# A change to a kernel

A Trainium2 kernel in raw Bass. Each change is traced through the code before it is run; then its result is given, and at the end why.

## The inputs

From the reference program:

~~~python
D_MODEL = 1024
BATCH = 1
SEQ = 256
DEPTH = 2
HEAD_DIM = 64
N_RET = 6
N_NSA = 6
N_KV = 2
HPG = N_NSA // N_KV
N_GM = 4
GM_DIM = 64
RET_W = N_RET * HEAD_DIM
NSA_W = N_NSA * HEAD_DIM
GM_W = N_GM * GM_DIM
MIX_W = RET_W + NSA_W + GM_W
RET_CHUNK = 128
CMP_LEN = 32
CMP_STRIDE = 16
SEL_BLOCK = 64
N_SEL = 16
WINDOW = 512
Q_BLOCK = 128
GM_CHUNK = 128
N_BUCKETS = 32
MAX_DISTANCE = 128
ROPE_THETA = 10000.0
D_FF = -(-8 * D_MODEL // (3 * 256)) * 256
SPLIT_SIZES = (RET_W, RET_W, RET_W, RET_W, NSA_W, 3 * 2 * N_KV * HEAD_DIM, 3 * N_NSA, 2 * GM_W)
IN_W = sum(SPLIT_SIZES)
EPS = 1e-6
BIG = 1e9
NEG = -1e30
DEPTH_2 = 1
D_MIX = D_MODEL
GLA_WIDTH = D_MIX // 2
S5_WIDTH = D_MIX - GLA_WIDTH
GLA_HEADS = 4
GLA_DV = GLA_WIDTH // GLA_HEADS
GLA_DK = GLA_DV // 2
GLA_LOWRANK = 16
GLA_TAU = 16.0
GLA_CHUNK = 64
S5_CH = 16
S5_GROUPS = S5_WIDTH // S5_CH
S5_STATE = 64
DT_MIN = 1e-3
DT_MAX = 1e-1
N_EXPERTS = 32
TOP_K = 4
D_FF_2 = D_MODEL
SWIGLU_ALPHA = 1.702
SWIGLU_LIMIT = 7.0
def setup_inputs(seed=0):
    out = dict(first_inputs(seed))
    for name, value in second_inputs(seed + 1).items():
        if name != "x":
            out[name + "_2"] = value
    return out
def setup_inputs(seed=0):
    import zlib
    import numpy as np
    out = dict(_drawn_inputs(seed))
    spreads = {}
    factors = {'nsa_q_gain': 8.0,
     'nsa_k_gain': 8.0,
     'gm_b': 3.543,
     'mix_post_g_2': 3.163,
     'ffn_post_g_2': 4.708,
     'b_alpha_2': 2.954,
     'gla_norm_g_2': 3.2,
     's5_lambda_re_2': 200.0,
     's5_lambda_im_2': 2.74,
     's5_log_dt_2': 2.872,
     's5_b_re_2': 13.504,
     's5_b_im_2': 10.036,
     's5_c_re_2': 3.508,
     's5_c_im_2': 3.536,
     's5_glu_b_2': 8.0,
     'router_b_2': 4.303,
     'exp_b_gu_2': 8.0,
     'exp_b_down_2': 8.0}
    for name, (base, spread) in spreads.items():
        noise = np.random.default_rng([zlib.crc32(name.encode()), seed]).standard_normal(out[name].shape)
        drawn = base * np.exp(spread * noise) if base else spread * noise
        out[name] = __import__('jax').numpy.asarray(drawn.astype(out[name].dtype))
    for name, factor in factors.items():
        out[name] = (out[name] * factor).astype(out[name].dtype)
    return out
~~~

## The kernel

This version passes the check below. Parts that the changes do not touch are left out, as marked.

~~~python
from contextlib import ExitStack
import numpy as np
import concourse.bass as bass
from concourse import mybir
F32 = mybir.dt.float32
I32 = mybir.dt.int32
U32 = mybir.dt.uint32
ALU = mybir.AluOpType
ACT = mybir.ActivationFunctionType
AX_X = mybir.AxisListType.X
P = 128
T, TT = 256, 2
D, KC = 1024, 8
# ... lines 14 to 35 left out
PC_N = 568 + 128
K_ID, K_GAIN, K_FLIP, K_COS, K_SIN, K_DEC, K_TRI = 0, 128, 136, 264, 328, 392, 392 + 6 * 256
K_CM = K_TRI + 128
K_SUT, K_ONE, K_IOTA, K_E32, K_RST, K_SEL, K_GM = (K_CM + 32 + i for i in (0, 128, 256, 384, 416, 672, 800))
K_I32 = K_GM + 128
K_BDK, K_BDV = K_I32 + 32, K_I32 + 38
K_EM = K_BDV + 6
K_ALL = K_EM + 128
N_EXPERTS = 32
SWIGLU_ALPHA, SWIGLU_LIMIT = 1.702, 7.0
TWO_PI = 6.283185307179586
TWO_PI_HI = 6.28125
ROUND = 1.5 * 2 ** 23
Q_MPRE, Q_FPRE, Q_ADB, Q_BAL, Q_LRE, Q_LIM, Q_LDT, Q_D, Q_GLB, Q_WA, Q_WL, Q_RW, Q_C, Q_RB, Q_BD = (
# ... lines 50 to 59 stand in the diff
    k[:, K_ID:K_ID + P] = np.eye(P)
    k[:, K_FLIP:K_FLIP + P] = np.eye(P)[::-1]
# ... lines 62 to 64 left out
    k[:, K_COS:K_COS + 64] = np.cos(ang).reshape(P, 64)
    k[:, K_SIN:K_SIN + 64] = np.sin(ang).reshape(P, 64)
    t = np.arange(T)
    for h in range(NH):
        lg = np.log(1.0 - 2.0 ** (-5.0 - h))
        d = t[None, :] - p[:, None]
        k[:, K_DEC + h * T:K_DEC + (h + 1) * T] = np.where(d >= 0, np.exp(np.maximum(d, 0) * lg), 0.0) * HD ** -0.5
    k[:, K_TRI:K_TRI + P] = p[None, :] >= p[:, None]
    end = 16 * np.arange(NCMP) + 31
    k[:, K_CM:K_CM + 30] = ((np.arange(TT)[None, :, None] * P + p[:, None, None]) >= end).reshape(P, 30)
    k[:, K_SUT:K_SUT + P] = p[:, None] < p[None, :]
    k[:, K_ONE:K_ONE + P] = 1.0
    k[:, K_IOTA:K_IOTA + P] = p % 64
    k[:, K_E32:K_E32 + 32] = np.arange(32)
    k[:, K_RST:K_RST + T] = t % 64 != 0
    k[:, K_SEL:K_SEL + P] = (p % 32 == 0)[:, None]
# ... lines 81 to 87 stand in the diff
    k = np.zeros((WIN_BUCKETS, 1024), np.float32)
    dist = 255 - np.arange(511)
# ... lines 90 to 96 left out
class Link:
# ... lines 98 to 103 left out
    def to(self, ins, sem, value):
        ins.then_inc(sem, 1)
        self.eng.wait_ge(sem, value)
# ... lines 107 to 122 left out
SLOTS, SLOT_TURNS = 10, 5
# ... lines 124 to 155 left out
def counts_before(steps):
    at, out = 0, {}
# ... lines 158 to 161 left out
PE2 = counts_before([("n_t", 2), ("al_p", 1), ("al_m", 1), ("ke_p", 1), ("sc_p", 1), ("dl_p", 1), ("o_p", 1), ("ot_p", 1), ("gl_p", 1),
# ... lines 163 to 166 left out
DVE2 = counts_before([("u_ang", 1), ("u_cs", 1), ("u_cm", 1), ("x_add_0", 1), ("n_y_0", 1), ("x_add_1", 1), ("n_xn_1", 1),
    ("n_hd_1", 4), ("u_ed", 1), ("al_d", 1), ("al_b", 1), ("al_q", 1), ("sc_d", 2), ("st_d", 1), ("go_d", 2), ("s5_d", 1), ("w_x2_0", 2), ("w_x2_1", 2), ("w_h1", 1),
    ("m_ch", 1), ("m_top", 1), ("m_gd", 1), ("m_cnt", 1), ("m_tab", 1), ("r_done", 2)])
def program(nc, a, out, scratch):
    ctx = ExitStack()
    with ctx:
# ... lines 173 to 187 left out
        par = sb("par", [P, PC_N])
        bm = sb("bm", [P, NH, T])
        K = sb("K", [P, K_ALL])
        tmp = sb("tmp", [P, 1536])
        st = sb("st", [P, 256])
# ... lines 193 to 198 left out
        PS = ctx.enter_context(nc.psum_tensor("PS", [P, 8, 512], F32))
        mix = xn
        hTf = hT[:, :, :].rearrange("p k t -> p (k t)")
        ws = ring[:, 4:6, :].rearrange("p s n -> p (s n)")
        mixT = ws[:, 0:2048].rearrange("p (k t) -> p k t", k=KC)
        S = [ws[:, 2048 + 384 * i:2432 + 384 * i] for i in range(4)]
# ... lines 205 to 213 left out
        tbf = tb[:, :, :, :].rearrange("p a b c -> p (a b c)")
        ident = K[:, K_ID:K_ID + P]
# ... lines 216 to 226 left out
        p2 = pf[:, 4096:4096 + Q_N]
        g_ffn = K[:, K_DEC:K_DEC + 1024]
# ... lines 229 to 241 left out
        macc = [tmp[:, 512 + 512 * i:1024 + 512 * i] for i in range(2)]
        vv2 = tmp[:, 0:1024].rearrange("p (t c) -> p t c", t=TT)
        blf = late[:, 13 * T:13 * T + 4 * NCMP * 16]
        cs, mc, s5v, ph = blf[:, 0:8], blf[:, 900:932], blf[:, 300:492], blf[:, 500:516]
        paux = par[:, 0:512]
        og, sgate = xn[:, :, 0:512], xn[:, :, 512:1024]
        sct = [half.rearrange("p (c t) -> p c t", c=4) for half in (par[:, 0:512], pf[:, Q_N + 4096:Q_N + 4608])]
        osq = hTf[:, 1024:2048]
# ... lines 250 to 252 left out
        zt = [K[:, K_DEC:K_DEC + 1024].rearrange("p (a n) -> p a n", a=2), xn[:, :, 512:1024]]
        yq = tTf[:, 1024:2048]
        dtile = [t.rearrange("p (a n) -> p a n", a=2) if len(t.shape) == 2 else t for t in (bmf[:, 0:1024], xn[:, :, 0:512], xn[:, :, 0:512], ssm[:, 0:2, :])]
# ... lines 256 to 270 stand in the diff
        shift_f, gain_f = mc[:, 16:24], mc[:, 24:32]
        mix_i = bmf[:, 416:432].bitcast(U32)
        item_i = bmf[:, 432:544].bitcast(I32)
        def slot_of(r, s):
            at = (6 * r + s) % SLOTS
# ... lines 276 to 282 stand in the diff
            s_ek s_gt s_gh s_sc s_sd s_ex s_sw s_tp s_pt s_pv s_t0 s_e3 s_c1 s_c2 s_c3 s_c4 s_c5 s_c6 s_bv s_c7 s_c8 s_c9 s_c10 s_c11
# ... lines 284 to 290 stand in the diff
        freed = [sem(f"freed{i}") for i in range(RING)]
        block = ctx.enter_context(nc.Block())
        def source(key, l):
# ... lines 294 to 303 left out
            return a["w_down"][l, :, 4 * n * D:(4 * n + m) * D], m * D
# ... lines 305 to 308 left out
        def _(sp):
            sp.dma_start(x[:, 0, :], a["x"][0, 0:P, :]).then_inc(g.s_id, 16)
            for n, (key, l) in enumerate(LOADS):
                if key[0] == "params":
                    sp.wait_ge(g.s_wo, TT * DEPTH)
                    sp.dma_start(p2, a["params_2"]).then_inc(g.r_par, 16)
                    sp.dma_start(ssm.rearrange("p i n -> p (i n)"), a["ssm_matrices"]).then_inc(g.r_ssm, 16)
                    sp.dma_start(g_row, a["ada_b_gates"].broadcast_to([P, 2048])).then_inc(g.r_row, 16)
                    sp.dma_start(post, a["post_gains"].broadcast_to([P, 2048])).then_inc(g.r_row, 16)
# ... lines 318 to 330 left out
                if n == LAYER_RING - 1:
                    sp.wait_ge(g.s_b0, 1)
                    sp.dma_start(scratch, brow).then_inc(g.s_b1, 16)
                    sp.dma_start(K[:, K_FLIP:K_ALL], a["constants"][:, K_FLIP:K_ALL]).then_inc(g.s_k, 16)
# ... lines 335 to 338 left out
            for s in FIRST_ORDER:
                sp.wait_ge(freed[s], USES_BEFORE[s] + 1)
                sp.dma_start(slot_of(0, s), a["exp_w"][0, s]).then_inc(landed[s], 16)
            sp.wait_ge(landed[3], 16 * LOADS_BEFORE[3] + 16)
            sp.dma_start(slot_of(1, 3), a["exp_w"][1, 3]).then_inc(landed[3], 16)
            sp.wait_ge(g.pe2, PE2["gl_p"] + 1)
            sp.wait_ge(landed[0], 16 * LOADS_BEFORE[0] + 16)
            sp.dma_start(slot_of(1, 0), a["exp_w"][1, 0]).then_inc(landed[0], 16)
            sp.wait_ge(g.dve2, DVE2["s5_d"] + 1)
            sp.wait_ge(landed[2], 16 * LOADS_BEFORE[2] + 16)
            sp.dma_start(slot_of(1, 2), a["exp_w"][1, 2]).then_inc(landed[2], 16)
            sp.wait_ge(g.pe2, PE2["m_bd"] + 1)
            sp.wait_ge(g.u_pa, 7)
            sp.wait_ge(g.dve2, DVE2["m_cnt"] + 1)
            sp.wait_ge(landed[1], 16 * LOADS_BEFORE[1] + 16)
            sp.dma_start(slot_of(1, 1), a["exp_w"][1, 1]).then_inc(landed[1], 16)
# ... lines 355 to 357 left out
            for e in range(1, N_EXPERTS):
                before, done = done, items_until(e - 1)
                for s in range(4 if e == 1 else 0, RING):
# ... lines 361 to 363 left out
                    sp.dma_start(slot_of(e % SLOT_TURNS, s), a["exp_w"][e, s]).then_inc(landed[s], 16)
            for t in range(TT):
                sp.wait_ge(g.dve2, DVE2["r_done"] + t + 1)
# ... lines 367 to 369 left out
        def _(act):
            link = Link(act, g.s_act)
            act.dma_start(K[:, 0:K_FLIP], a["constants"][:, 0:K_FLIP]).then_inc(g.s_id, 16)
# ... lines 373 to 381 left out
            for l in range(DEPTH):
                def turned(done, n, t, gain):
                    for c in range(4, 8):
                        ins = nc.scalar.activation(hT[:, c, P * t:P * t + P], PS[:, 5 + 2 * t, P * (c - 4):P * (c - 4) + P], ACT.Copy,
                                                   scale=gain[:, c:c + 1])
# ... lines 387 to 394 left out
                for t in range(TT):
                    act.wait_ge(g.s_xt, TT * l + t + 1)
                    turned(g.s_ha, TT * l, t, (K[:, K_GAIN:K_GAIN + 8], par[:, PC_ATTN:PC_ATTN + 8])[l])
                    if l == 0 and t == 0:
                        act.dma_start(par[:], a["layer_params"][0]).then_inc(g.s_par, 16)
# ... lines 400 to 407 left out
                def keys_turned(br, bank):
                    for gr in range(2):
                        for h2 in range(2):
                            rows = slice(64 * gr, 64 * gr + 64)
                            ins = nc.scalar.activation(tT[64 * h2:64 * h2 + 64, 9 + 2 * br + gr, :], PS[rows, bank, 0:256], ACT.Copy,
                                                       scale=par[rows, PC_KG + 1 + br:PC_KG + 2 + br])
# ... lines 414 to 417 left out
                def exps(p):
                    for i in range(2):
# ... lines 420 to 422 left out
                        link(nc.scalar.activation(s[:, 0:256], s[:, 0:256], ACT.Exp, scale=-1.0, bias=st[:, 64 + 2 * c + 1:64 + 2 * c + 2],
                                                  accum_out=st[:, 96 + 2 * c + 1:96 + 2 * c + 2]))
                        link.to(nc.scalar.activation(s[:, 256:384], s[:, 256:384], ACT.Exp, scale=-1.0, bias=st[:, 64 + 2 * c:64 + 2 * c + 1],
                                                     accum_out=st[:, 96 + 2 * c:96 + 2 * c + 1]), g.s_ex, l * 12 + c + 1)
# ... lines 427 to 489 left out
                if l + 1 < DEPTH:
                    act.dma_start(par[:], a["layer_params"][l + 1]).then_inc(g.s_par, 16)
# ... lines 492 to 520 left out
            def shifted(c, t, bank, col):
                return nc.scalar.activation(hT[:, c, P * t:P * t + P], PS[:, bank, P * (c % 4):P * (c % 4) + P], ACT.Identity,
                                            bias=mc[:, col + c:col + c + 1], scale=mc[:, col + 8 + c:col + 9 + c])
            act.wait_ge(g.pe2, PE2["n_t"] + 1)
# ... lines 525 to 531 left out
            act.wait_ge(g.pe2, PE2["n_t"] + 2)
# ... lines 533 to 543 left out
            act.wait_ge(g.pe2, PE2["al_p"] + 1)
            copied(alr, PS[0:16, 5, 0:256], g.act2, ACT2["al_e"] + 1)
            act.wait_ge(g.pe2, PE2["al_m"] + 1)
# ... lines 547 to 581 left out
            act.wait_ge(g.pe2, PE2["ke_p"] + 1)
            copied(ke.rearrange("p t c -> p (t c)"), PS[:, 0, :], g.act2, ACT2["ke_e"] + 1)
            def gelu_tanh(q0, q1, value):
                act.wait_ge(g.y_g1, value)
# ... lines 586 to 591 left out
            act.wait_ge(g.pe2, PE2["o_p"] + 1)
# ... lines 593 to 597 left out
            act.wait_ge(g.pe2, PE2["ot_p"] + 1)
            link.to(nc.scalar.activation(hT[:, 0:4, :].rearrange("p (b c) t -> p b (c t)", b=2), PS[:, 6:8, :], ACT.Copy, scale=p2[:, Q_GG:Q_GG + 1]),
                    g.act2, ACT2["ot_e"] + 1)
            act.wait_ge(g.pe2, PE2["gl_p"] + 1)
            for q in range(4):
                link.to(nc.scalar.activation(yw[:, 256 * q:256 * q + 256], PS[:, q // 2, 256 * (q % 2):256 * (q % 2) + 256], ACT.Tanh,
                                             scale=0.25, bias=s5v[:, GLB][:, q:q + 1]), g.act2, ACT2["gl_s"] + q + 1)
            act.wait_ge(g.dve2, DVE2["s5_d"] + 1)
            for q in range(4):
                act.dma_start(bgu[32 * q:32 * q + 32, :], a["exp_b_gu"][:, 512 * q:512 * q + 512]).then_inc(g.m_bg, 16)
            def mixed_squares(t, nh):
                act.wait_ge(g.pe2, PE2["w_o"] + 2 * t + nh + 1)
# ... lines 610 to 625 left out
            act.wait_ge(g.pe2, PE2["w_t0"] + 1)
            copied(hT[:, :, 0:P], PS[:, 6:8, :].rearrange("p b (c n) -> p (b c) n", c=4), g.act2, ACT2["w_h0"] + 1)
            act.wait_ge(g.pe2, PE2["w_lc"] + 1)
            copied(lrow, PS[:, 0, 0:32], g.act2, ACT2["w_lc"] + 1)
            act.wait_ge(g.pe2, PE2["w_lr0"] + 1)
            copied(lgT[:, 0, :], PS[:, 2, 0:P], g.act2, ACT2["w_l0"] + 1)
            residual_squares(1)
            act.wait_ge(g.pe2, PE2["w_t1"] + 2)
            copied(hT[:, 4:8, P:2 * P], PS[:, 1, :].rearrange("p (c n) -> p c n", c=4), g.act2, ACT2["w_h1"] + 1)
            act.wait_ge(g.pe2, PE2["w_lr1"] + 1)
            copied(lgT[:, 1, :], PS[:, 3, 0:P], g.act2, ACT2["w_l1"] + 1)
# ... lines 637 to 643 stand in the diff
            items = act.value_load(item_i[0:1, ENDS_AT + 31:ENDS_AT + 32], min_val=N_EXPERTS, max_val=MAX_ITEMS)
            with act.Fori(0, items) as n:
# ... lines 646 to 661 stand in the diff
            def rsqrt(src, n, parts=P, dst=None):
                y, q = st[0:parts, 160:160 + n] if dst is None else dst, st[0:parts, 184:184 + n]
                link(v.tensor_scalar(sti[0:parts, 0:n], src.bitcast(I32), 1, None, ALU.logical_shift_right))
                link(v.tensor_scalar(y.bitcast(I32), sti[0:parts, 0:n], -1.0, 1597463007.0, ALU.mult, ALU.add))
                for _ in range(3):
                    link(v.scalar_tensor_tensor(q, y, -0.5, y, ALU.mult, ALU.mult))
                    link(v.tensor_tensor(q, q, src, ALU.mult))
                    link(v.scalar_tensor_tensor(y, q, 1.5, y, ALU.add, ALU.mult))
                return y
            def mean_eps(n, width, parts=P):
                s = st[0:parts, 208:208 + n]
                link(v.tensor_scalar(s, s, 1.0 / width, EPS, ALU.mult, ALU.add))
                return s
# ... lines 675 to 686 left out
            def modulated(m):
                for i in range(2):
                    n = 2 * m + i
                    slot, use = PLACE[("ada", n), 1]
                    v.wait_ge(landed[slot], 16 * use + 16)
                    if i == 0 and m >= 1:
                        v.wait_ge(g.d_ps, m)
                    wt = ring[:, slot, :].rearrange("p (k n) -> p k n", k=KC)
                    link(v.tensor_scalar(macc[i], wt[:, 0, :], cs[:, 0:1], None, ALU.mult))
                    for k in range(1, KC - 1):
                        link(v.scalar_tensor_tensor(macc[i], wt[:, k, :], cs[:, k:k + 1], macc[i], ALU.mult, ALU.add))
                    ins = v.scalar_tensor_tensor(macc[i], wt[:, KC - 1, :], cs[:, KC - 1:KC], macc[i], ALU.mult, ALU.add)
                    link.to(ins, g.d_acc, n + 1)
                    v.sem_inc(freed[slot], 1)
            def modulation_taken(m):
# ... lines 702 to 709 left out
                at, i = 8 * m, m // 3
# ... lines 711 to 1054 left out
            v.wait_ge(g.pe2, PE2["n_t"] + 2)
# ... lines 1056 to 1085 left out
            def rotated_back(q):
                v.wait_ge(g.u_pa, q + 2)
# ... lines 1088 to 1127 left out
            v.wait_ge(g.u_pa, 1)
            v.wait_ge(g.pe2, PE2["sc_p"] + 1)
# ... lines 1130 to 1132 left out
            v.wait_ge(g.pe2, PE2["dl_p"] + 1)
# ... lines 1134 to 1182 left out
            def ranked(t):
                v.wait_ge(g.pe2, PE2[f"w_ls{t}"] + 1)
# ... lines 1185 to 1195 left out
            v.wait_ge(g.pe2, PE2["w_t1"] + 1)
            link.to(v.tensor_copy(hT[:, 0:4, P:2 * P], PS[:, 0, :].rearrange("p (c n) -> p c n", c=4)), g.dve2, DVE2["w_h1"] + 1)
            def expert_row(ch, e, value):
                ch.to(v.tensor_scalar(esel, K[:, K_EM:K_EM + P], K[:, bass.ds(e + K_I32, 1)], None, ALU.mult), g.m_es, value)
# ... lines 1200 to 1204 left out
            idx = mst[:, 96:112].rearrange("p (t k) -> p t k", t=TT)[:, :, 0:4].unsqueeze(3).broadcast_to([P, TT, 4, 32])
            link(v.tensor_tensor(hot8, K[:, K_E32:K_E32 + 32].unsqueeze(1).unsqueeze(1).broadcast_to([P, TT, 4, 32]), idx, ALU.is_equal))
# ... lines 1207 to 1209 left out
            expert_row(link, 0, 1)
            v.wait_ge(g.pe2, PE2["m_rk"] + 1)
            rk = PS[:, 0, 0:64].rearrange("p (t e) -> p t e", t=TT)
            link(v.scalar_tensor_tensor(rank, rk, 1.0, chosen, ALU.add, ALU.mult))
# ... lines 1214 to 1238 stand in the diff
            v.wait_ge(g.act2, ACT2["m_exp"] + 1)
            top = mst[:, 0:8].rearrange("p (t k) -> p t k", t=TT)
            link(v.tensor_reduce(mst[:, 8:10], top, AX_X, ALU.add))
            link(v.reciprocal(mst[:, 8:10], mst[:, 8:10]))
            link(v.tensor_tensor(top, top, mst[:, 8:10].unsqueeze(2).broadcast_to([P, TT, 4]), ALU.mult))
# ... lines 1244 to 1252 stand in the diff
            link(v.tensor_tensor(tmp[:, 32:63], tmp[:, 32:63], K[:, K_E32 + 1:K_E32 + 32], ALU.add))
            link.to(v.tensor_copy(item_i[:, ENDS_AT:ENDS_AT + 32], tmp[:, 32:64]), g.dve2, DVE2["m_cnt"] + 1)
            modulated(link, 1)
            half = MAX_ITEMS // 2
            below = tmp[:, 512:512 + 32 * half].rearrange("p (j e) -> p j e", j=half)
            for j in (0, half):
                link(v.tensor_tensor(below, tmp[:, 32:64].unsqueeze(1).broadcast_to([P, half, 32]),
                                     K[:, K_IOTA + j:K_IOTA + j + half].unsqueeze(2).broadcast_to([P, half, 32]), ALU.is_le))
                link(v.tensor_reduce(owner[:, j:j + half], below, AX_X, ALU.add))
            link(v.tensor_scalar(owner, owner, float(N_EXPERTS - 1), None, ALU.min))
            link(v.tensor_copy(item_i[:, 0:MAX_ITEMS], owner))
# ... lines 1264 to 1315 stand in the diff
                slot, use = PLACE[key, l]
                pe.wait_ge(landed[slot], 16 * use + 16)
                return ring[:, slot, :]
            def transposes(src, first, done):
                for c in range(KC):
                    for t in range(TT):
                        ins = pe.transpose(PS[:, first + c // 2, 256 * (c % 2) + 128 * t:256 * (c % 2) + 128 * t + 128],
                                           src[:, t, 128 * c:128 * c + 128], ident)
                ins.then_inc(done, 1)
            def turn_x(t, done):
                for c in range(KC):
                    ins = pe.transpose(PS[:, 4 + 2 * t + c // 4, P * (c % 4):P * (c % 4) + P], x[:, t, P * c:P * c + P], ident)
                ins.then_inc(done, 1)
            def summed(m):
                for i in range(2):
                    pe.wait_ge(g.d_acc, 2 * m + i + 1)
                    bank = 4 + 2 * ((m + 1) % 2) + i
                    if m % 3 == 2:
                        ins = pe.matmul(PS[:, bank, :], K[:, K_ONE:K_ONE + P], macc[i], start=True, stop=True)
                    else:
                        for c in range(4):
                            ins = pe.matmul(PS[:, bank, c:c + 1], macc[i][:, P * c:P * c + P], K[:, K_ONE:K_ONE + 1], start=True, stop=True)
                ins.then_inc(g.d_ps, 1)
# ... lines 1339 to 1346 left out
            for l in range(DEPTH):
# ... lines 1348 to 1393 left out
                def turn_queries():
                    pe.wait_ge(g.s_n1, l + 1)
                    for c in range(4):
                        for t in range(TT):
                            bank, o = ((4, 0), (4, 256), (5, 0), (3, 0))[c]
# ... lines 1399 to 1428 left out
                def values(p):
                    pe.wait_ge(g.s_pt, l * 12 + 2 * p + 2)
                    at, vs = [], []
# ... lines 1432 to 1436 left out
                    first = p // 3 == 0 and p % 3 in (0, 2)
                    for i, (rows, bank, o) in enumerate(at):
                        pe.matmul(PS[rows, bank, o:o + 256], vs[i][0], PT[i][:, 0:256], start=first, stop=False, skip_group_check=True)
                    for i, (rows, bank, o) in enumerate(at):
                        pe.matmul(PS[rows, bank, o + 128:o + 256], vs[i][1], PT[i][:, 256:384], start=False, stop=False,
                                  skip_group_check=True).then_inc(g.s_pv, 1)
# ... lines 1443 to 1463 left out
                def compressed_keys():
                    pe.wait_ge(g.s_c6, l + 1)
                    pe.transpose(PS[:, 5, 0:30], kc[0:30, 2, :], ident[0:30, 0:30]).then_inc(g.s_c7, 1)
# ... lines 1467 to 1844 left out
            def logits(t):
                pe.matmul(PS[:, 2 + t, 256:288], lgT[:, t, :], K[:, K_I32:K_I32 + 32], start=True, stop=True).then_inc(g.pe2, 1)
            pe.wait_ge(g.dve2, DVE2["w_x2_0"] + 2)
            turn_residual(0, 6, range(KC))
            pe.wait_ge(g.u_pa, 6)
            for k in range(KC):
                pe.matmul(PS[:, 0, 0:32], K[:, K_ONE:K_ONE + P], rws[:, 32 * k:32 * k + 32], start=k == 0, stop=False)
            pe.matmul(PS[:, 0, 0:32], ident, p2[:, Q_RB:Q_RB + 32], start=False, stop=True).then_inc(g.pe2, 1)
# ... lines 1853 to 1871 left out
            sut, one = K[:, K_SUT:K_SUT + P], K[:, K_ONE:K_ONE + P]
# ... lines 1873 to 1876 left out
            pe.matmul(PS[:, 0, 64:96], one, chosen[:, 1, :], start=False, stop=True).then_inc(g.pe2, 1)
# ... lines 1878 to 1891 stand in the diff
            pe.wait_ge(g.dve2, DVE2["m_gd"] + 1)
            for t in range(TT):
                for j in range(4):
                    ins = pe.matmul(PS[32 * j:32 * j + 32, 1, P * t:P * t + P], gates[:, t, :], ident, start=True, stop=True, skip_group_check=True)
# ... lines 1896 to 1958 stand in the diff
                for r in range(SLOT_TURNS):
                    with pe.Fori(items_until(SLOT_TURNS * m + (r - 1)), items_until(SLOT_TURNS * m + r)) as n:
                        item(n, r)
            for r in range(N_EXPERTS % SLOT_TURNS):
# ... lines 1963 to 1975 stand in the diff
            pool.wait_ge(g.s_k, 16)
            for l in range(DEPTH):
                pool.wait_ge(g.s_par, 16 * l + 16)
                wsp = par[:, PC_WS:PC_WS + 512].rearrange("p (g t) -> p g t", g=4)
                link.to(pool.tensor_tensor(wsp, wsp, K[:, K_TRI:K_TRI + P].unsqueeze(1).broadcast_to([P, 4, P]), ALU.mult), g.s_ws, l + 1)
                cos, sin = (K[:, o:o + 64].rearrange("p (t f) -> p t f", t=TT).unsqueeze(2).broadcast_to([P, TT, 6, 32]) for o in (K_COS, K_SIN))
# ... lines 1982 to 2052 left out
            for slot in range(RING):
                pool.wait_ge(landed[slot], LOADS_BEFORE[slot] * 16 + 16)
                pool.sem_inc(g.m_w, 1)
            pool.wait_ge(g.dve2, DVE2["m_tab"] + 1)
            items = pool.value_load(item_i[0:1, ENDS_AT + 31:ENDS_AT + 32], min_val=N_EXPERTS, max_val=MAX_ITEMS)
            with pool.Fori(1, items) as n:
                e = pool.value_load(item_i[0:1, bass.ds(n, 1)], min_val=0, max_val=N_EXPERTS - 1)
                for slot in range(RING):
                    pool.wait_ge(landed[slot], (e + LOADS_BEFORE[slot]) * 16 + 16)
                    pool.sem_inc(g.m_w, 1)
def layouts(i):
# ... lines 2064 to 2079 left out
    lp[:, :, PC_ATTN:PC_ATTN + 8] = f["attn_norm"].reshape(DEPTH, KC, P).transpose(0, 2, 1)
    lp[:, :, PC_FFN:PC_FFN + 8] = f["ffn_norm"].reshape(DEPTH, KC, P).transpose(0, 2, 1)
    for half in range(2):
        rows = slice(64 * half, 64 * half + 64)
# ... lines 2084 to 2086 left out
        lp[:, rows, PC_PE:PC_PE + 32] = pe.transpose(0, 3, 1, 2).reshape(DEPTH, 64, 32)
    lp[:, :, PC_GB:PC_GB + 4] = f["gm_b"].transpose(0, 2, 1)
    lp[:, :, PC_WS:PC_WS + 512] = f["gm_ws"].transpose(0, 3, 1, 2).reshape(DEPTH, P, 512)
    lp[:, 0:64, PC_W2:PC_W2 + 128] = f["cmp_w2"].transpose(0, 2, 1, 3).reshape(DEPTH, 64, 128)
# ... lines 2091 to 2094 left out
    w2 = f["w_in_2"][0]
    cols = np.concatenate([w2[:, 1552:2064], w2[:, 0:1536]], axis=1)
# ... lines 2097 to 2105 stand in the diff
    a["post_gains"] = np.concatenate([f["mix_post_g_2"], f["ffn_post_g_2"]], axis=1)
    q = np.zeros((P, Q_N), np.float32)
    def column(at, v):
        q[:, at:at + v.size // P] = v.reshape(-1, P).T
# ... lines 2110 to 2120 left out
    q[:, Q_WL:Q_WL + 128] = w2[:, 1536:1552].reshape(KC, P, 16).transpose(1, 0, 2).reshape(P, 128)
# ... lines 2122 to 2124 left out
    q[:, Q_BD:Q_BD + 1024] = np.tile(f["exp_b_down_2"][0], (4, 1))
# ... lines 2126 to 2128 left out
        tile, rows, half = g // 8, 16 * (g % 8), 64 * (g % 2)
# ... lines 2130 to 2142 left out
    scratch = nc.dram_tensor("bias_rows", (NH, 512), F32, kind="Internal").ap()
    program(nc, a, out, scratch)
    return run(nc, [arrays], core_ids=[0]).results[0]["out"]
~~~

## The check

Each version is built for the chip and then run in the instruction-level simulator with its race detector on. The run must end, and the outputs must be finite and agree with the reference within bounds. A version can fail by a data race, a semaphore race, a deadlock, NaN or inf, wrong values, a read of memory that it has not written, or a refusal by the build. The simulator fills memory that was never written with NaN and refuses most reads of bytes that still belong to an earlier tile.

## Change 1, to the kernel above

~~~diff
--- before.py
+++ after.py
@@ -50,10 +50,11 @@
     0, 8, 16, 64, 66, 82, 98, 114, 118, 122, 378, 506, 762, 770, 802)
 Q_GG = 802 + 1024
 Q_N = Q_GG + 2
-ENDS_AT = 64
+ENDS_AT = 66
 DT, MAG, ANG, SIN_, COS_, T1, T2, ABR, ABI, FRE, FIM, GLB = (slice(16 * i, 16 * i + 16) for i in range(12))
-MOE_STEPS = 9
-MAX_ITEMS = N_EXPERTS + 16
+MOE_STEPS = 6
+MAX_ITEMS = N_EXPERTS + 32
+ITEM = 32
 def shape_constants():
     k = np.zeros((P, K_ALL), np.float32)
     p = np.arange(P)
@@ -81,7 +82,7 @@
     k[:, K_GM:K_GM + P] = (p[:, None] <= p[None, :]) & (p[:, None] // 64 == p[None, :] // 64)
     k[:, K_BDK:K_BDK + 6] = (p // 64)[:, None] == (np.arange(6) % 2)[None, :]
     k[:, K_BDV:K_BDV + 6] = (p // NCMP)[:, None] == np.arange(6)[None, :]
-    k[:, K_EM:K_EM + P] = (p % 64 // 32)[:, None] == (p // 64)[None, :]
+    k[:, K_EM:K_EM + P] = (p // 32)[:, None] == (p // 32)[None, :]
     k[:, K_I32:K_I32 + 32] = (p % 32)[:, None] == np.arange(32)[None, :]
     return k
 def bucket_constants():
@@ -256,15 +257,15 @@
         gst = [K[:, K_DEC + 1024:K_DEC + 1280], K[:, K_DEC + 1280:K_DEC + 1536], tmp[:, 1024:1280]]
         glu_w = post.rearrange("p (k n) -> p k n", k=4)
         bgu = bmf[:, 1024:1536]
-        mgs, mth = tmp[:, 512:1024], K[:, K_DEC + 1024:K_DEC + 1536]
+        mgs, mth = tmp[:, 512:768], K[:, K_DEC + 1024:K_DEC + 1280]
         gT = bmf[:, 768:1024]
-        mus, aT, ysb, xg = (tbf[:, 512 * i:512 * i + 512] for i in range(4))
+        mus, aT, ysb, xg = (tbf[:, 512 * i:512 * i + 256] for i in range(4))
         hot1, hotw = (tbf[:, 2048 + 256 * i:2304 + 256 * i].rearrange("p (t m) -> p t m", t=TT) for i in range(2))
         pwT = tbf[:, 2560:2816]
         mst = bmf[:, 0:128]
         gates, chosen, rank = (bmf[:, 128 + 64 * i:192 + 64 * i].rearrange("p (t e) -> p t e", t=TT) for i in range(3))
         oh2, esel = bmf[:, 320:352], bmf[:, 640:768]
-        xr = par[:, 0:512]
+        xr = par[:, 0:256]
         lgT = tbf[:, 1536:1792].rearrange("p (t n) -> p t n", t=TT)
         lrow = bmf[:, 544:576]
         rw, rws = p2[:, Q_RW:Q_RW + 256], tmp[:, 1280:1536]
@@ -276,7 +277,7 @@
             if at >= 8:
                 return late[:, 0:4096] if at == 8 else tenth[:]
             return mega[:, 4096 * at:4096 * at + 4096]
-        oacc = hTf.rearrange("p (t n) -> p t n", t=TT)
+        normed = hTf.rearrange("p (t n) -> p t n", t=TT)
         tmp2 = tmp[:, 0:1024]
         hot8, gated8 = (tmp[:, 576 + 256 * i:832 + 256 * i].rearrange("p (t k e) -> p t k e", t=TT, k=4) for i in range(2))
         names = """s_dve s_act s_x s_id s_k s_oh s_par s_b0 s_b1 s_b2 s_b3 s_b4 s_bm s_tab s_xf s_xt s_hd s_ha s_y s_pj s_pd s_pa s_n1 s_n2 s_tq s_tk s_eq
@@ -284,7 +285,7 @@
             s_c12 s_c13 s_c14 s_c15 s_na s_nb s_rope s_t1 s_e1 s_rs s_rd s_rp s_rq s_rg s_rm s_g1 s_g2 s_g3 s_ws s_gp s_gm s_mg s_mge
             s_mr s_mre s_wo s_xa s_xt2 s_hd2 s_ha2 s_dg s_rb s_re s_gu s_gr s_pf s_th s_actv s_dn s_df s_out r_par r_ssm r_row r_glu
             d_acc d_ps d_ev u_p u_ea qk_p qk_e vo_p vo_e u_de u_e u_bu u_bd u_sc u_pd u_c u_y y_g1 y_g2 y_gd u_pl u_pa m_bg m_p m_xg m_xr
-            m_xt m_xge m_w m_hw m_pw m_pwe  m_gs m_th m_a m_at m_ate m_y m_ye m_s m_sd m_es m_dve m_f m_fs pe2 act2 dve2""".split()
+            m_xt m_xge m_w m_hw m_pw m_pwe  m_gs m_th m_a m_at m_ate m_y m_ye m_s m_es m_dve m_f m_fs pe2 act2 dve2""".split()
         sems = {n: sem(n) for n in names}
         g = type("Semaphores", (), sems)
         landed = [sem(f"landed{i}") for i in range(RING)]
@@ -637,7 +638,7 @@
             act.wait_ge(g.dve2, DVE2["m_top"] + 1)
             link.to(nc.scalar.activation(mst[:, 0:8], mst[:, 0:8], ACT.Exp), g.act2, ACT2["m_exp"] + 1)
             act.wait_ge(g.m_xg, 1)
-            nc.scalar.activation(xr, PS[:, 3, :], ACT.Copy).then_inc(g.m_xr, 1)
+            nc.scalar.activation(xr, PS[:, 3, 0:256], ACT.Copy).then_inc(g.m_xr, 1)
             act.wait_ge(g.pe2, PE2["m_gp"] + 1)
             copied(gT, PS[:, 1, 0:256], g.act2, ACT2["m_gc"] + 1)
             act.wait_ge(g.dve2, DVE2["m_cnt"] + 1)
@@ -646,16 +647,23 @@
                 act.wait_ge(g.m_gs, n + 1)
                 nc.scalar.activation(mth, mgs, ACT.Tanh, scale=0.5 * SWIGLU_ALPHA).then_inc(g.m_th, 1)
                 act.wait_ge(g.m_xg, n + 2)
-                nc.scalar.activation(xr, PS[:, 3, :], ACT.Copy).then_inc(g.m_xr, 1)
+                nc.scalar.activation(xr, PS[:, 3, 0:256], ACT.Copy).then_inc(g.m_xr, 1)
                 act.wait_ge(g.m_at, n + 1)
-                nc.scalar.activation(aT, PS[:, 4, :], ACT.Copy, scale=0.5).then_inc(g.m_ate, 1)
+                nc.scalar.activation(aT, PS[:, 2, 0:256], ACT.Copy, scale=0.5).then_inc(g.m_ate, 1)
                 act.wait_ge(g.m_y, n + 1)
                 act.sem_inc(freed[5], 1)
-                act.wait_ge(g.m_s, 2 * n + 2)
-                nc.scalar.activation(ysb, PS[:, 2, :], ACT.Copy).then_inc(g.m_ye, 1)
-            for t in range(TT):
-                act.wait_ge(g.m_f, t + 1)
-                nc.scalar.activation(tbf[:, 1024 * t:1024 * t + 1024], oacc[:, t, :], ACT.Square, accum_out=st[:, 230 + t:231 + t]).then_inc(g.m_fs, 1)
+                act.wait_ge(g.m_s, n + 1)
+                nc.scalar.activation(ysb, PS[:, 1, 0:256], ACT.Copy).then_inc(g.m_ye, 1)
+            for h in range(2):
+                if h == 0:
+                    act.wait_ge(g.m_s, items + 1)
+                else:
+                    act.wait_ge(g.m_f, 1)
+                for t in range(TT):
+                    at = 230 + 2 * h + t
+                    ins = nc.scalar.activation(tbf[:, 512 * at - 512 * 230:512 * at - 512 * 229].rearrange("p (b n) -> p b n", b=2),
+                                               PS[:, 4 + 2 * h:6 + 2 * h, 256 * t:256 * t + 256], ACT.Square, accum_out=st[:, at:at + 1])
+                    ins.then_inc(g.m_fs, 1)
         @block.vector
         def _(v):
             link = Link(v, g.s_dve)
@@ -1214,25 +1222,25 @@
             link(v.tensor_scalar(rank, rank, -1.0, None, ALU.add))
             def gather_rows(ch, e, value):
                 for t in range(TT):
-                    ins = v.tensor_scalar(hot1[:, t, 0:64], K[:, K_IOTA:K_IOTA + 64], rank[:, t, bass.ds(e, 1)], st[:, 238 + t:239 + t], ALU.is_equal, ALU.mult)
+                    ins = v.tensor_scalar(hot1[:, t, 0:ITEM], K[:, K_IOTA:K_IOTA + ITEM], rank[:, t, bass.ds(e, 1)], st[:, 238 + t:239 + t], ALU.is_equal, ALU.mult)
                     if t == 0:
                         ch(ins)
                     else:
                         ch.to(ins, g.m_p, value)
             def scatter_rows(ch, e, value):
                 for t in range(TT):
-                    ins = v.tensor_scalar(hotw[:, t, :], K[:, K_IOTA:K_IOTA + P], rank[:, t, bass.ds(e, 1)], gates[:, t, bass.ds(e, 1)], ALU.is_equal, ALU.mult)
+                    ins = v.tensor_scalar(hotw[:, t, :].rearrange("p (j n) -> p j n", j=4),
+                                          K[:, K_IOTA:K_IOTA + ITEM].unsqueeze(1).broadcast_to([P, 4, ITEM]), rank[:, t, bass.ds(e, 1)], gates[:, t, bass.ds(e, 1)], ALU.is_equal, ALU.mult)
                     if t == 0:
                         ch(ins)
                     else:
                         ch.to(ins, g.m_hw, value)
-                for t in range(TT):
-                    ch(v.tensor_scalar(rank[:, t, bass.ds(e, 1)], rank[:, t, bass.ds(e, 1)], -64.0, None, ALU.add))
+                ch(v.tensor_scalar(rank[:, :, bass.ds(e, 1)], rank[:, :, bass.ds(e, 1)], -float(ITEM), None, ALU.add))
             def modulated(ch, value):
                 v.wait_ge(g.m_xt, value)
-                to = xg.rearrange("p (c h n) -> p c h n", c=4, h=2)
-                scale, bias = (m.rearrange("p (h c) -> p c h", h=2).unsqueeze(3).broadcast_to([P, 4, 2, 64]) for m in (gain_f, shift_f))
-                ch(v.tensor_tensor(to, PS[:, 3, :].rearrange("p (c h n) -> p c h n", c=4, h=2), scale, ALU.mult))
+                to = xg.rearrange("p (c q n) -> p c q n", c=2, q=4)
+                scale, bias = (m.rearrange("p (q c) -> p c q", q=4).unsqueeze(3).broadcast_to([P, 2, 4, ITEM]) for m in (gain_f, shift_f))
+                ch(v.tensor_tensor(to, PS[:, 3, 256:512].rearrange("p (c q n) -> p c q n", c=2, q=4), scale, ALU.mult))
                 ch.to(v.tensor_tensor(to, to, bias, ALU.add), g.m_xge, value)
             ch = Link(v, g.m_dve)
             gather_rows(ch, 0, 1)
@@ -1244,9 +1252,11 @@
             link(v.tensor_tensor(gated8, hot8, top.unsqueeze(3).broadcast_to([P, TT, 4, 32]), ALU.mult))
             link.to(v.tensor_reduce(gates, gated8.rearrange("p t k e -> p t e k"), AX_X, ALU.add), g.dve2, DVE2["m_gd"] + 1)
             ends, owner = tmp[:, 0:32], tmp[:, 64:64 + MAX_ITEMS]
-            link(v.tensor_scalar(ends, PS[:, 0, 64:96], 64.5, None, ALU.is_gt))
-            for lim_ in (128.5, 192.5):
-                link(v.scalar_tensor_tensor(ends, PS[:, 0, 64:96], lim_, ends, ALU.is_gt, ALU.add))
+            whole = tmp[:, 128:160].bitcast(I32)
+            link(v.tensor_scalar(ends, PS[:, 0, 64:96], -1.0, 0.0, ALU.add, ALU.max))
+            link(v.tensor_copy(whole, ends))
+            link(v.tensor_scalar(whole, whole, 5, None, ALU.logical_shift_right))
+            link(v.tensor_copy(ends, whole))
             link(v.tensor_tensor_scan(tmp[:, 32:64], K[:, K_ONE:K_ONE + 32], ends, 0.0, ALU.mult, ALU.add))
             link(v.tensor_scalar(tmp[:, 63:64], tmp[:, 63:64], float(N_EXPERTS), None, ALU.add))
             link(v.tensor_copy(item_i[:, ENDS_AT - 1:ENDS_AT], K[:, K_E32:K_E32 + 1]))
@@ -1264,52 +1274,37 @@
             link.to(v.tensor_copy(item_i[:, MAX_ITEMS:MAX_ITEMS + 1], owner[:, MAX_ITEMS - 1:MAX_ITEMS]), g.dve2, DVE2["m_tab"] + 1)
             items = v.value_load(item_i[0:1, ENDS_AT + 31:ENDS_AT + 32], min_val=N_EXPERTS, max_val=MAX_ITEMS)
             scatter_rows(ch, 0, 1)
-            v.wait_ge(g.pe2, PE2["m_bd"] + 1)
-            for b, bank in enumerate((2, 4, 6)):
-                link(v.tensor_copy(oacc[:, b // 2, 512 * (b % 2):512 * (b % 2) + 512], PS[:, bank, :]))
-            link.to(v.tensor_copy(oacc[:, 1, 512:1024], PS[:, 7, :]), g.m_sd, 1)
-            def add_half(ch, t, value):
-                for h in range(2):
-                    o = oacc[:, t, 512 * h:512 * h + 512]
-                    ins = v.tensor_tensor(o, o, PS[:, 6 + h, :], ALU.add)
-                    if h == 0:
-                        ch(ins)
-                    else:
-                        ch.to(ins, g.m_sd, value)
             with v.Fori(0, items) as n:
                 ch.enter(n, MOE_STEPS)
                 after = v.value_load(item_i[0:1, bass.ds(n + 1, 1)], min_val=0, max_val=N_EXPERTS - 1)
                 v.wait_ge(g.m_xg, n + 1)
                 gather_rows(ch, after, n + 2)
                 v.wait_ge(freed[3], n + SUMS_BEFORE)
-                ch.to(v.tensor_scalar(mgs, PS[:, 0, :], SWIGLU_LIMIT, None, ALU.min), g.m_gs, n + 1)
-                ch(v.tensor_scalar(mus, PS[:, 1, :], SWIGLU_LIMIT, -SWIGLU_LIMIT, ALU.min, ALU.max))
+                ch.to(v.tensor_scalar(mgs, PS[:, 0, 0:256], SWIGLU_LIMIT, None, ALU.min), g.m_gs, n + 1)
+                ch(v.tensor_scalar(mus, PS[:, 0, 256:512], SWIGLU_LIMIT, -SWIGLU_LIMIT, ALU.min, ALU.max))
+                expert_row(ch, after, n + 2)
                 v.wait_ge(g.m_th, n + 1)
                 ch(v.scalar_tensor_tensor(mth, mth, 1.0, mgs, ALU.add, ALU.mult))
                 ch.to(v.scalar_tensor_tensor(mus, mus, 1.0, mth, ALU.add, ALU.mult), g.m_a, n + 1)
-                v.wait_ge(g.m_s, 2 * n + 1)
-                add_half(ch, 0, 2 * n + 2)
-                expert_row(ch, after, n + 2)
                 v.wait_ge(g.m_pw, n + 1)
+                ch.to(v.tensor_copy(pwT, PS[:, 1, 256:512]), g.m_pwe, n + 2)
+                modulated(ch, n + 2)
                 scatter_rows(ch, after, n + 2)
-                modulated(ch, n + 2)
-                v.wait_ge(g.m_s, 2 * n + 2)
-                ch.to(v.tensor_copy(pwT, PS[:, 5, 0:256]), g.m_pwe, n + 2)
-                add_half(ch, 1, 2 * n + 3)
             ch.leave(items)
+            v.wait_ge(g.u_pa, 7)
+            v.wait_ge(g.m_s, items + 1)
+            def gained_rows(h):
+                gain_rows = g_ffn[:, 512 * h:512 * h + 512].rearrange("p (j n) -> p j n", j=2).unsqueeze(2).broadcast_to([P, 2, TT, 256])
+                return v.tensor_tensor(normed[:, :, 512 * h:512 * h + 512].rearrange("p t (j n) -> p j t n", j=2),
+                                       PS[:, 4 + 2 * h:6 + 2 * h, :].rearrange("p j (t n) -> p j t n", t=TT), gain_rows, ALU.mult)
+            link.to(gained_rows(1), g.m_f, 1)
+            v.wait_ge(g.m_fs, 2)
+            link(gained_rows(0))
+            v.wait_ge(g.m_fs, 4)
+            link(v.tensor_tensor(st[:, 208:210], st[:, 230:232], st[:, 232:234], ALU.add))
+            y2 = rsqrt(mean_eps(2, D), 2)
             for t in range(TT):
-                v.wait_ge(g.m_s, 2 * items + t + 1)
-                o = oacc[:, t, :].rearrange("p (b n) -> p b n", b=2)
-                v.tensor_tensor(o, o, PS[:, 3 * t:3 * t + 2, :], ALU.add).then_inc(g.m_f, 1)
-                v.wait_ge(g.m_f, t + 1)
-            v.wait_ge(g.u_pa, 7)
-            link(v.tensor_tensor(tmp[:, 0:1024], oacc[:, 0, :], g_ffn, ALU.mult))
-            v.wait_ge(g.m_fs, 2)
-            link(v.tensor_copy(st[:, 208:210], st[:, 230:232]))
-            y2 = rsqrt(mean_eps(2, D), 2)
-            link.to(v.scalar_tensor_tensor(x[:, 0, :], tmp[:, 0:1024], y2[:, 0:1], x[:, 0, :], ALU.mult, ALU.add), g.dve2, DVE2["r_done"] + 1)
-            link(v.tensor_tensor(tmp[:, 0:1024], oacc[:, 1, :], g_ffn, ALU.mult))
-            link.to(v.scalar_tensor_tensor(x[:, 1, :], tmp[:, 0:1024], y2[:, 1:2], x[:, 1, :], ALU.mult, ALU.add), g.dve2, DVE2["r_done"] + 2)
+                link.to(v.scalar_tensor_tensor(x[:, t, :], normed[:, t, :], y2[:, t:t + 1], x[:, t, :], ALU.mult, ALU.add), g.dve2, DVE2["r_done"] + t + 1)
         @block.tensor
         def _(pe):
             def arrived(key, l):
@@ -1878,14 +1873,14 @@
             def gather(value):
                 pe.wait_ge(g.m_p, value)
                 for t in range(TT):
-                    for h in range(2):
-                        ins = pe.matmul(PS[64 * h:64 * h + 64, 3, :], hot1[:, t, 0:64], x[:, t, 512 * h:512 * h + 512],
+                    for q in range(4):
+                        ins = pe.matmul(PS[32 * q:32 * q + 32, 3, 0:256], hot1[:, t, 0:ITEM], x[:, t, 256 * q:256 * q + 256],
                                         start=t == 0, stop=t == 1, skip_group_check=True)
                 ins.then_inc(g.m_xg, 1)
             def turn_gathered(value):
                 pe.wait_ge(g.m_xr, value)
-                for c in range(4):
-                    ins = pe.transpose(PS[:, 3, P * c:P * c + P], xr[:, P * c:P * c + P], ident)
+                for c in range(2):
+                    ins = pe.transpose(PS[:, 3, 256 + P * c:256 + P * c + P], xr[:, P * c:P * c + P], ident)
                 ins.then_inc(g.m_xt, 1)
             idle_products(1, 4)
             gather(1)
@@ -1896,63 +1891,67 @@
             ins.then_inc(g.pe2, 1)
             turn_gathered(1)
             pe.wait_ge(g.act2, ACT2["m_gc"] + 1)
-            for b, bank in enumerate((2, 4, 6, 7)):
-                rows_b = slice(32 * b, 32 * b + 32)
-                ins = pe.matmul(PS[:, bank, :], gT[rows_b, P * (b // 2):P * (b // 2) + P], p2[rows_b, Q_BD + 512 * (b % 2):Q_BD + 512 * (b % 2) + 512],
-                                start=True, stop=True)
+            def summed(t, j):
+                return PS[:, 4 + j, 256 * t:256 * t + 256]
+            for t in range(TT):
+                for j in range(4):
+                    rows = slice(32 * j, 32 * j + 32)
+                    ins = pe.matmul(summed(t, j), gT[rows, P * t:P * t + P], p2[rows, Q_BD + 256 * j:Q_BD + 256 * j + 256],
+                                    start=t == 0, stop=False, skip_group_check=True)
             ins.then_inc(g.pe2, 1)
             pe.wait_ge(g.m_bg, 64)
             pe.wait_ge(g.dve2, DVE2["m_cnt"] + 1)
             items = pe.value_load(item_i[0:1, ENDS_AT + 31:ENDS_AT + 32], min_val=N_EXPERTS, max_val=MAX_ITEMS)
-            def scatter_half(t, value):
-                pe.wait_ge(g.m_sd, value)
-                for h in range(2):
-                    rows = slice(64 * h, 64 * h + 64)
-                    ins = pe.matmul(PS[:, 6 + h, :], pwT[rows, P * t:P * t + P], ysb[rows, :], start=True, stop=True)
+            def bias_rows(value):
+                pe.wait_ge(g.m_es, value)
+                pe.matmul(PS[:, 0, :], esel, bgu, start=True, stop=False, skip_group_check=True)
+            def scatter(value):
+                pe.wait_ge(g.m_pwe, value)
+                pe.wait_ge(g.m_ye, value)
+                for t in range(TT):
+                    for j in range(4):
+                        rows = slice(32 * j, 32 * j + 32)
+                        ins = pe.matmul(summed(t, j), pwT[rows, P * t:P * t + P], ysb[rows, :], start=False, stop=False, skip_group_check=True)
                 ins.then_inc(g.m_s, 1)
             def item(n, r):
-                pe.wait_ge(g.m_es, n + 1)
-                for b in range(2):
-                    rows = slice(64 * b, 64 * b + 64)
-                    pe.matmul(PS[:, b, :], esel[rows, :], bgu[rows, :], start=True, stop=False, skip_group_check=True)
                 pe.wait_ge(g.m_xge, n + 1)
                 for s in range(4):
                     pe.wait_ge(g.m_w, n * RING + s + 1)
                     for kk in range(2):
                         k = 2 * s + kk
-                        o = P * (k % 4) + 64 * (k // 4)
-                        for b in range(2):
-                            for h in range(2):
-                                w = 2048 * kk + 1024 * b + 512 * h
-                                ins = pe.matmul(PS[64 * h:64 * h + 64, b, :], xg[:, o:o + 64], slot_of(r, s)[:, w:w + 512],
-                                                start=False, stop=k == KC - 1, skip_group_check=True)
+                        o = P * (k % 2) + ITEM * (k // 2)
+                        for j in range(4):
+                            w = 2048 * kk + 512 * j
+                            ins = pe.matmul(PS[32 * j:32 * j + 32, 0, :], xg[:, o:o + ITEM], slot_of(r, s)[:, w:w + 512],
+                                            start=False, stop=k == KC - 1, skip_group_check=True)
                     ins.then_inc(freed[s], 1)
                 gather(n + 2)
-                pe.wait_ge(g.m_pwe, n + 1)
-                pe.wait_ge(g.m_ye, n + 1)
-                scatter_half(0, 2 * n + 1)
-                pe.wait_ge(g.m_a, n + 1)
-                for c in range(4):
-                    ins = pe.transpose(PS[:, 4, P * c:P * c + P], mus[:, P * c:P * c + P], ident)
-                ins.then_inc(g.m_at, 1)
+                scatter(n + 1)
                 pe.wait_ge(g.m_hw, n + 1)
                 for t in range(TT):
-                    ins = pe.transpose(PS[:, 5, P * t:P * t + P], hotw[:, t, :], ident)
+                    ins = pe.transpose(PS[:, 1, 256 + P * t:256 + P * t + P], hotw[:, t, :], ident)
                 ins.then_inc(g.m_pw, 1)
                 turn_gathered(n + 2)
+                pe.wait_ge(g.m_a, n + 1)
+                for c in range(2):
+                    ins = pe.transpose(PS[:, 2, P * c:P * c + P], mus[:, P * c:P * c + P], ident)
+                ins.then_inc(g.m_at, 1)
+                bias_rows(n + 2)
                 pe.wait_ge(g.m_ate, n + 1)
+                pe.wait_ge(g.m_pwe, n + 2)
                 for c in range(KC):
                     s = 4 + c // 4
                     if c % 4 == 0:
                         pe.wait_ge(g.m_w, n * RING + s + 1)
-                    for h in range(2):
-                        o = 1024 * (c % 4) + 512 * h
-                        ins = pe.matmul(PS[64 * h:64 * h + 64, 2, :], aT[:, P * (c % 4) + 64 * (c // 4):P * (c % 4) + 64 * (c // 4) + 64],
-                                        slot_of(r, s)[:, o:o + 512], start=c == 0, stop=c == KC - 1, skip_group_check=True)
+                    o = P * (c % 2) + ITEM * (c // 2)
+                    for j in range(4):
+                        w = 1024 * (c % 4) + 256 * j
+                        ins = pe.matmul(PS[32 * j:32 * j + 32, 1, 0:256], aT[:, o:o + ITEM], slot_of(r, s)[:, w:w + 256],
+                                        start=c == 0, stop=c == KC - 1, skip_group_check=True)
                     if c == 3:
                         ins.then_inc(freed[s], 1)
                 ins.then_inc(g.m_y, 1)
-                scatter_half(1, 2 * n + 2)
+            bias_rows(1)
             def items_until(e):
                 return pe.value_load(item_i[0:1, bass.ds(e + ENDS_AT, 1)], min_val=0, max_val=MAX_ITEMS)
             with pe.Fori(0, N_EXPERTS // SLOT_TURNS) as m:
@@ -1963,13 +1962,7 @@
                 e = N_EXPERTS // SLOT_TURNS * SLOT_TURNS + r
                 with pe.Fori(items_until(e - 1), items_until(e)) as n:
                     item(n, r)
-            pe.wait_ge(g.m_ye, items + 1)
-            pe.wait_ge(g.m_pwe, items + 1)
-            for t in range(TT):
-                for h in range(2):
-                    rows = slice(64 * h, 64 * h + 64)
-                    ins = pe.matmul(PS[:, 3 * t + h, :], pwT[rows, P * t:P * t + P], ysb[rows, :], start=True, stop=True)
-                ins.then_inc(g.m_s, 1)
+            scatter(items + 1)
         @block.gpsimd
         def _(pool):
             link = Link(pool, g.u_pl)
@@ -2097,9 +2090,9 @@
     a["w_in_2"] = rows_first(cols[None], 512)[0]
     a["s5_glu_w"] = np.ascontiguousarray(f["s5_glu_w_2"][0].reshape(4, P, 512).transpose(1, 0, 2)).reshape(P, 2048)
     a["w_out_2"] = rows_first(f["w_out_2"], 512)[0]
-    a["exp_b_gu"] = f["exp_b_gu_2"][0]
+    a["exp_b_gu"] = np.ascontiguousarray(f["exp_b_gu_2"][0].reshape(N_EXPERTS, 2, 4, 256).transpose(0, 2, 1, 3)).reshape(N_EXPERTS, 2048)
     ew = np.empty((N_EXPERTS, RING, P, 4096), np.float32)
-    ew[:, 0:4] = f["exp_w_gu_2"][0].reshape(N_EXPERTS, 4, 2, P, 2048).transpose(0, 1, 3, 2, 4).reshape(N_EXPERTS, 4, P, 4096)
+    ew[:, 0:4] = f["exp_w_gu_2"][0].reshape(N_EXPERTS, 4, 2, P, 2, 4, 256).transpose(0, 1, 3, 2, 5, 4, 6).reshape(N_EXPERTS, 4, P, 4096)
     ew[:, 4:6] = f["exp_w_down_2"][0].reshape(N_EXPERTS, 2, 4, P, 1024).transpose(0, 1, 3, 2, 4).reshape(N_EXPERTS, 2, P, 4096)
     a["exp_w"] = ew
     a["ada_b_gates"] = np.concatenate([f["ada_b_2"][:, 2048:3072], f["ada_b_2"][:, 5120:6144]], axis=1)
~~~

### Trace

**Step 1. The hunks, in order.**
- Constants: `ENDS_AT` 64→66, `MOE_STEPS` 9→6, `MAX_ITEMS` 48→64, new `ITEM = 32`.
- `K_EM` becomes block-diagonal over four quadrants.
- Views: `mgs`, `mth`, `mus`, `aT`, `ysb`, `xg` and `xr` shrink to 256 columns; `oacc` becomes `normed`; semaphore `m_sd` goes.
- ACT: narrower copies from banks 3, 2 and 1; one `m_s` per item; four squares straight from banks 4-7 into `st` 230-233.
- DVE: 32-row one-hots, one rank update, `ends` by integer shift, no `add_half`, a new tail with `gained_rows`.
- PE: gather and gate/up in four column tiles, sums held in banks 4-7, `bias_rows` a step ahead, one `scatter`.
- Host: `exp_b_gu` and gate/up weights permuted.

**Step 2. Item table.** `item_i = bmf[:, 432:544]` has 112 words. Owners fill 0..63, the repeat is word 64, the zero is word 65 and the ends are 66..97. Nothing overlaps. The loop reads `n + 1` up to 64 at most. With 1024 assignments, the sum of floor((c-1)/32)+1 is at most 63 when every expert is used. Empty experts add one each through `ALU.max` with 0, and the total stays within 64.

**Step 3. `ends` arithmetic.** Count 33 gives 32, shifted by 5 gives 1, hence two items; count 32 gives 0, hence one. `whole = tmp[:, 128:160]` lies past `owner = tmp[:, 64:128]`. The shift has the form used in `rsqrt`. Each step passes through `link`.

**Step 4. Does the larger `below` hit live bytes?** `half` is 32, so it covers tmp 512:1536, newly including `rws` at 1280:1536. PE reads `rws` before its `w_lc` increment, and DVE has passed `PE2["m_rk"]`, later on the same in-order engine. `hot8` and `gated8` are consumed by linked DVE operations first. `K_IOTA + 32` holds 32..63 because the constant is `p % 64`, so the second half is correct. The hidden pool step behind `u_pa` 7 is not printed and is not guessed at.

**Step 5. Link count.** `ch(...)` per trip: gather 1, `mus` 2, `mth` 3, the modulated multiply 4, scatter t=0 5, rank 6. The others are `ch.to`. The old body counts to 9 in the same way, so 6 agrees.

**Step 6. Gather indices.** Quadrant q, row 32q+i, holds x columns 256q..256q+255. Transpose c puts feature 128(2q+c)+p at column 128c+32q+i. Gate/up uses `o = P * (k % 2) + ITEM * (k // 2)`; k=5 gives 128+64, which is q=2, c=1. The gain view `(q c) -> c q` picks column 2q+c. These agree.

**Step 7. Weights and biases.** The host order after p is kk, j, gate/up, n, so 2048kk+512j begins with 256 gate columns and then 256 up columns. `esel[p, m]` is 1 where p = 32(m//32)+e. `bgu[32q+e]` is row e, columns 512q onwards, permuted the same way. The DVE split 0:256 and 256:512 of bank 0 matches. The `mus` transposes and `w = 1024 * (c % 4) + 256 * j` give output columns 256j in quadrant j of bank 1.

**Step 8. Do the accumulators keep their bits?** In bank 4+j, t=0 with `start` clears the bank's bits and writes columns 0:256. t=1 without `start` finds clear bits and overwrites. Later scatters find both halves set and add. No other matmul in the loop touches banks 4-7. The Trainium skill's PSUM page warns that two row tiles may not write one bank at once; here row tile j only writes bank 4+j. The gather, gate/up and down products are full-K column tiles, which may share a bank. The accumulation is never marked `stop`, but that page says `last_mm` has no effect; the group check is skipped.

**Step 9. Bank 1, shared by `hotw` transposes and the down product.** The transposes follow `scatter`, which waits `m_ye` n+1, so ACT has finished the previous `ysb` copy. DVE copies `pwT` after `m_pw`, and PE waits `m_pwe` n+2 before the down product with `start=c == 0`. ACT reads 0:256 only after `m_y`. For trip 0, ACT's `gT` read is covered by the `m_gc` wait.

**Step 10. Banks 0, 2 and 3.** `bias_rows(n + 2)` starts bank 0 after `m_a` n+1, which DVE raises after both clips completed. `bias_rows(1)` follows the `m_cnt` wait, so the count read is over. Bank 2 is rewritten only after `m_ate`. In bank 3 ACT reads 0:256 before `m_xr`, and the transposes write 256:512 afterwards. DVE's read ends before `m_xge`, which PE awaits before the next gather.

**Step 11. SBUF reuse.** `esel`: `expert_row` in trip n follows the `freed[3]` wait, and `bias_rows(n+1)` precedes those matmuls. The same wait protects `xg` and `mus`. `hotw` and `pwT` are rewritten after `m_pw` n+1, `hot1` after `m_xg` n+1, and `ysb` after `m_s` n+1. `scatter(1)` needs initial `pwT`, `ysb`, `m_pwe` and `m_ye`; those lines are left out, and the old item 0 waited for the same value 1.

**Step 12. Is there a wait cycle?** In trip 0 PE finishes gate/up, gathers with `m_p` 2, scatters 1, transposes with `m_hw` 1, and waits `m_xr` 2. ACT needs `m_gs` 1 and `m_xg` 2, both available. DVE gets `m_th` 1, raises `m_a` 1, then waits `m_pw` 1, already issued. `m_es` 2 precedes `m_a` 1. ACT's `m_s` 1 is already raised when `m_y` 1 arrives. Trip 1 shifts each value by one. The last `scatter(items + 1)` gets `m_pwe` and `m_ye` of items+1. No cycle forms.

**Step 13. Repeated expert.** Rank drops by 32 after the scatter one-hot and before the next gather one-hot, so rank 40 becomes 8 in the second item. Unchosen -1 only falls. The [P,2,1] update is legal.

**Step 14. Tail.** ACT reads banks 4-5 while DVE reads 6-7; then `m_f` 1 lets ACT into 6-7 and `m_fs` 2 lets DVE into 4-5. No bank is shared. The squares land in tbf 0:2048, whose PE readers ended before `m_s` items+1; the `xg` part waits for `m_f`, after DVE's last write there. All three `gained_rows` operands are [P,2,2,256] with one PSUM input. Bank 4+2h+j maps to columns 512h+256j. `m_fs` 4 precedes the sum of 230:232 and 232:234. The last gather reads `x` before `m_s` items+1, so the update of `x` is safe.

**Step 15. Weighing.** No fault was found in the indices, counts or orderings. The riskiest new access is the long accumulation in banks 4-7 beside the end reads by two engines; it is closed by `start=t == 0` per bank and by the `m_f`/`m_fs` exchange. What remains uncertain is in left-out lines: the initial zeroing and pool work near tmp 1280:1536. The forecast is a pass.

Verdict before the run: it passes the check (chance of passing: 85 in 100).

### Result

The version passed the check. It also gave the right result on a Trainium2 chip.

## Why change 1 passed

A near version failed with a data race:

~~~text
PsumBankConflict: PSUM bank conflict (core 0): PE WRITE(PS) and the earlier PE WRITE(PS) both use PSUM bank 4, partitions 0-31, and nothing orders them: the earlier instruction is PE instruction #2086 and engine PE is only synchronized with PE instructions through #2083. PSUM collision: two Tensor Engine matmuls from different row tiles (stationary operands at SBUF partitions 0 and 32, tiling mode 32x128) write the same PSUM bank quadrant (partitions 0-127 and 0-127) without ordering. The PE array runs different row tiles of one tiling mode concurrently; on trn2 this is NRT error 1004 (PSUM_COLLISION) at 4 or more fp32 columns per matmul and silently wrong sums at 1-2 columns.
[cut]
~~~

From that version to this one (the hunks that bear on the fault; 2 others are left out):

~~~diff
--- before.py
+++ after.py
@@ -56,5 +56,4 @@
 MAX_ITEMS = N_EXPERTS + 32
 ITEM = 32
-SCATTER_ROUNDS = (((0, 0), (0, 2), (1, 1), (1, 3)), ((0, 1), (0, 3), (1, 0), (1, 2)))
 def shape_constants():
     k = np.zeros((P, K_ALL), np.float32)
@@ -1889,10 +1893,10 @@
             pe.wait_ge(g.act2, ACT2["m_gc"] + 1)
             def summed(t, j):
-                return PS[:, 4 + 2 * t + j // 2, 256 * (j % 2):256 * (j % 2) + 256]
-            for first, pairs in zip((True, False), SCATTER_ROUNDS):
-                for t, j in pairs:
+                return PS[:, 4 + j, 256 * t:256 * t + 256]
+            for t in range(TT):
+                for j in range(4):
                     rows = slice(32 * j, 32 * j + 32)
                     ins = pe.matmul(summed(t, j), gT[rows, P * t:P * t + P], p2[rows, Q_BD + 256 * j:Q_BD + 256 * j + 256],
-                                    start=first, stop=False, skip_group_check=True)
+                                    start=t == 0, stop=False, skip_group_check=True)
             ins.then_inc(g.pe2, 1)
             pe.wait_ge(g.m_bg, 64)
@@ -1905,6 +1909,6 @@
                 pe.wait_ge(g.m_pwe, value)
                 pe.wait_ge(g.m_ye, value)
-                for pairs in SCATTER_ROUNDS:
-                    for t, j in pairs:
+                for t in range(TT):
+                    for j in range(4):
                         rows = slice(32 * j, 32 * j + 32)
                         ins = pe.matmul(summed(t, j), pwT[rows, P * t:P * t + P], ysb[rows, :], start=False, stop=False, skip_group_check=True)
~~~

The likeliest place to break is the set of long sums in banks 4-7. Each product has K = 32, so the four slices j run as four row tiles. The PSUM page states the deciding rule: different row tiles may not write one bank at the same time, and software must keep them apart. The message reports the same rule.

Here `return PS[:, 4 + j, 256 * t:256 * t + 256]` gives row tile j bank 4+j for both values of t, so two row tiles never meet in a bank. `start=t == 0` clears each bank once. The t=1 columns then overwrite on clear bits, and later scatters add.

The near version used `4 + 2 * t + j // 2`, which put (0, 0) and (0, 1) both in bank 4. `SCATTER_ROUNDS` only placed them in different rounds of one PE stream, with no wait between rounds. The message names bank 4 and stationary operands at partitions 0 and 32, which are j = 0 and j = 1. It does not say which loop held #2086; the bias products and `scatter` shared that mapping.

The chip run of this version gave the right result. The near version on a chip is not run, but the PSUM page measured this kind of collision there.

The trace in hindsight. The forecast was right. Step 8 decided it: it set the row-tile rule against the mapping and found that "row tile j only writes bank 4+j". Step 14 checked that the tail reads follow the same layout and stay on separate bank pairs. Recounted: six `ch` steps per trip, an item total of at most 63, and tbf 0:2048 for four squares of 512. Step 11 rested on left-out lines for the initial `m_pwe` and `m_ye`, and steps 4 and 15 left the pool work and initial zeroing open. The pass settles these doubts for the tested inputs in the simulator, and the chip result agrees.

To carry over. When a PSUM sum is split over row tiles with K below 128, list the bank that each row tile writes. Give each row tile its own bank, because spacing the matmuls apart in the PE stream does not order them.
